# A change to a kernel

A Trainium2 kernel in raw Bass. Each change is traced through the code before it is run; then its result is given, and at the end why.

## The inputs

From the reference program:

~~~python
D_MODEL = 2048
BATCH = 1
SEQ = 256
DEPTH = 1
CHUNK = 64
D_MIX = D_MODEL
D_A = D_MIX // 2
D_B = D_MIX // 4
D_C = D_MIX - D_A - D_B
CONV_A = 3
GMLP_BLOCK = 128
HEADS_B = 4
HEAD_DIM_B = D_B // HEADS_B
CONV_C = 31
D_IN = 3 * D_A + 2 * D_B + 2 * D_C
N_EXPERTS = 32
N_GROUPS = 8
EXPERTS_PER_GROUP = N_EXPERTS // N_GROUPS
TOP_K = 2
D_EXPERT = D_MODEL // 4
MOE_BLOCK = 256
LN_EPS = 1e-5
DEEPNORM_ALPHA = (2 * DEPTH) ** 0.25
DEEPNORM_BETA = (8 * DEPTH) ** -0.25
kernel_name = "hybrid_conv_gmlp_conformer_grouped_moe_deepnorm"
_drawn_inputs = setup_inputs
def setup_inputs(seed: int = 0) -> dict:
    key = jax.random.key(seed)
    ks = jax.random.split(key, 24)
    L, D, E, F = DEPTH, D_MODEL, N_EXPERTS, D_EXPERT
    nrm = lambda k, shape, scale: jax.random.normal(k, shape, jnp.float32) * scale
    return {
        "x": nrm(ks[0], (BATCH, SEQ, D), 1.0),
        "ln_in_g": 1.0 + nrm(ks[1], (D,), 0.02),
        "ln_in_b": nrm(ks[2], (D,), 0.02),
        "w_in": nrm(ks[3], (L, D, D_IN), D ** -0.5),
        "conv_a": nrm(ks[4], (L, CONV_A, D_A), CONV_A ** -0.5),
        "gate_ws": nrm(ks[5], (L, HEADS_B, GMLP_BLOCK, GMLP_BLOCK), GMLP_BLOCK ** -0.5),
        "gate_bs": 1.0 + nrm(ks[6], (L, HEADS_B, GMLP_BLOCK), 0.1),
        "ln_v_g": 1.0 + nrm(ks[7], (L, D_B), 0.02),
        "ln_v_b": nrm(ks[8], (L, D_B), 0.02),
        "conv_c": nrm(ks[9], (L, CONV_C, D_C), CONV_C ** -0.5),
        "conv_c_b": nrm(ks[10], (L, D_C), 0.02),
        "ln_c_g": 1.0 + nrm(ks[11], (L, D_C), 0.02),
        "ln_c_b": nrm(ks[12], (L, D_C), 0.02),
        "w_out": nrm(ks[13], (L, D_MIX, D), DEEPNORM_BETA * D_MIX ** -0.5),
        "ln1_g": 1.0 + nrm(ks[14], (L, D), 0.02),
        "ln1_b": nrm(ks[15], (L, D), 0.02),
        "w_router": nrm(ks[16], (D, E), D ** -0.5),
        "b_router": nrm(ks[17], (E,), 0.01),
        "w1": nrm(ks[18], (L, E, D, F), D ** -0.5),
        "w3": nrm(ks[19], (L, E, D, F), D ** -0.5),
        "w2": nrm(ks[20], (L, E, F, D), DEEPNORM_BETA * F ** -0.5),
        "ln2_g": 1.0 + nrm(ks[21], (L, D), 0.02),
        "ln2_b": nrm(ks[22], (L, D), 0.02),
    }
def setup_inputs(seed=0):
    import zlib
    import numpy as np
    out = dict(_drawn_inputs(seed))
    spreads = {}
    factors = {'ln_v_g': 8.0,
     'ln_v_b': 14.447,
     'conv_c_b': 3.38,
     'ln_c_g': 13.762,
     'ln_c_b': 8.0,
     'ln2_g': 7.641,
     'ln2_b': 7.818}
    for name, (base, spread) in spreads.items():
        noise = np.random.default_rng([zlib.crc32(name.encode()), seed]).standard_normal(out[name].shape)
        drawn = base * np.exp(spread * noise) if base else spread * noise
        out[name] = __import__('jax').numpy.asarray(drawn.astype(out[name].dtype))
    for name, factor in factors.items():
        out[name] = (out[name] * factor).astype(out[name].dtype)
    return out
~~~

## The kernel

This version passes the check below. Parts that the changes do not touch are left out, as marked.

~~~python
from contextlib import ExitStack
import concourse.bass as bass
from concourse import mybir
P = 128
F32 = mybir.dt.float32
F32R = mybir.dt.float32r
I32 = mybir.dt.int32
ALU = mybir.AluOpType
ACT = mybir.ActivationFunctionType
AX_X = mybir.AxisListType.X
EPS = 1e-5
ALPHA = 2.0 ** 0.25
FAR = 1e30
def hybrid_layer(nc, x, ln_in_g, ln_in_b, w_in, conv_a, gate_ws, gate_bs, ln_v_g, ln_v_b,
                 conv_c, conv_c_b, ln_c_g, ln_c_b, w_out, ln1_g, ln1_b, w_router, b_router,
                 w1, w3, w2, ln2_g, ln2_b, out):
    _, SEQ, D = x.shape
    TT = SEQ // P
    KT = D // P
    TAPS_A, D_A = conv_a.shape[1:]
    TAPS_C, D_C = conv_c.shape[1:]
# ... lines 22 to 24 left out
    E = w_router.shape[1]
    FE = w1.shape[3]
    FT = FE // P
    CW = 512
    CT = CW // P
    NG, GE = 8, 4
    CAP = 64
    BLOCKS = SEQ // CAP
    PAIRS = E // 2
    NC = D // CW
    N_IN = w_in.shape[2] // CW
    N_OUT = NC
    N_MIX = N_IN + N_OUT
    STEP_UNITS = 12
    SLOTS = 8
# ... lines 40 to 46 stand in the diff
    assert TT == 2 and BLK == P and D_A == 2 * CW and D_B == D_C == CW and HEADS == CT
    assert TWO * STEP_UNITS % SLOTS == 0 and PAIRS % TWO == 0
    UNIT = 4
    UNITS = KT // UNIT
    U_LEN = UNIT * CW
    UNIT_FLOATS = 2 * U_LEN
    assert UNIT_FLOATS == HALF * CW == TT * D
# ... lines 54 to 62 left out
    in_cols = [CA0, CG0, V0, U0] + [c + h * CW for h in range(2) for c in (C0, XA0, B0)]
    N_FIRST = 4
    assert len(in_cols) == N_IN
    with ExitStack() as ctx:
        def sb(name, shape, dt=F32):
            return ctx.enter_context(nc.sbuf_tensor(name, shape, dt))
        def sem(name):
            return ctx.enter_context(nc.semaphore(name))
# ... lines 71 to 73 left out
        ring = sb("ring", [P, SLOTS - 2, UNIT_FLOATS])
        slot0 = sb("slot0", [P, UNIT_FLOATS])
        area_a = sb("area_a", [P, TT, D])
# ... lines 77 to 82 left out
        psum = ctx.enter_context(nc.psum_tensor("psum", [P, 8, CW], F32))
        raw_bytes = 4 * 2 * UNIT_FLOATS
        w_high = [nc.alloc_sbuf_tensor_at(f"w_high{b}", [P, UNIT, CW], F32R, offset=ring_at + raw_bytes + 4 * U_LEN * b)
                  for b in range(SPLITS)]
        w_low = [nc.alloc_sbuf_tensor_at(f"w_low{q}", [P, UNIT, CW], F32R, offset=ring_at + 4 * U_LEN * q)
# ... lines 88 to 90 left out
        assert raw_bytes + 4 * (U_LEN * SPLITS + KT * SEQ) <= 4 * 5 * UNIT_FLOATS
# ... lines 92 to 94 left out
        flat_a = area_a[:].rearrange("p t d -> p (t d)")
# ... lines 96 to 106 left out
        at = 0
        smalls = []
        for parts, width in ((CT, PAD_C + SEQ), (CT, PAD_A + SEQ), (1, CW), (CT, ROWS), (HEADS, BLK), (HEADS, BLK),
                             (1, P)):
            smalls.append(slot0[:, at:at + parts * width].rearrange("p (c s) -> p c s", c=parts))
            at += parts * width
        assert at <= UNIT_FLOATS
# ... lines 114 to 121 left out
        before = sb("before", [P, P])
        slot_no = sb("slot_no", [P, 2 * TT, CAP])
# ... lines 124 to 131 left out
        c_rstd = sb("c_rstd", [P, 2, SEQ])
        rank = sb("rank", [P, TT, (BLOCKS + 1) * E])
        gate = sb("gate", [P, TT, (BLOCKS + 1) * E])
        one_hot = sb("one_hot", [P, 2, TT, 2 * CAP])
# ... lines 136 to 139 left out
        y_sb = flat_d[:, 0:NC * CW].rearrange("p (b d) -> p b d", b=NC)
        y_high, y_low = (nc.alloc_sbuf_tensor_at(f"y_{name}", [P, 2, CW], F32R, offset=d_at + 4 * 2 * CW * i)
                         for i, name in enumerate(("high", "low")))
        silu_h, hidden, hidden_2, rt_2 = (flat_d[:, n * CW:(n + 1) * CW] for n in (4, 5, 6, 7))
# ... lines 144 to 146 left out
        router_w = sb("router_w", [P, 2 * KT * E])
        w_rt, w_scaled = (router_w[:, n * KT * E:(n + 1) * KT * E].rearrange("p (k e) -> p k e", k=KT)
                          for n in range(2))
        w_sums, logit_rows = (one_hot[:, 1, t, 0:2 * E].rearrange("p (r e) -> p r e", r=2) for t in range(2))
        logit_bias = one_hot[:, 0].rearrange("p t s -> p (t s)")[:, 0:TT * E]
# ... lines 152 to 157 stand in the diff
        s_brt = sem("router_shift_loaded")
        s_rt, s_g2, s_gain = sem("router_weights_loaded"), sem("ln2_rows_loaded"), sem("gain_loaded")
        s_x = [sem(f"x_loaded{t}") for t in range(TT)]
        s_small, s_ws, s_g, s_vrow, s_out = (
            sem(n) for n in ("rows_loaded", "ws_loaded", "ln_rows_loaded", "v_rows_loaded", "stored"))
        raw_loaded = [sem(f"raw_unit_loaded{i}") for i in range(UNITS)]
        s_ln, ln_turned, ln_chan_ready = sem("ln_rows_loaded_small"), sem("ln_rows_turned"), sem("ln_chan_ready")
        h_cm_ready = [sem(f"h_channel_major_ready{i}") for i in range(2)]
# ... lines 166 to 172 stand in the diff
        high_ready, low_ready = sem("high_ready"), sem("low_ready")
        in_high, in_low = sem("in_high_ready"), sem("in_low_ready")
        consts = sem("consts_ready")
        units_done = sem("units_done")
        experts_done = sem("expert_units_done")
# ... lines 178 to 181 left out
        scale_ready, normed, stats_done = sem("norm_scale_ready"), sem("normed"), sem("stats_done")
# ... lines 183 to 187 left out
        x1_ready, rows_scaled = sem("scaled_x1_ready"), sem("ln1_rows_scaled")
# ... lines 189 to 199 left out
        gather_ready, gather_drained = sem("gather_ready"), sem("gather_drained")
        silu_ready, hidden_ready = sem("silu_ready"), sem("hidden_ready")
        ht_ready, ht_drained = sem("hidden_t_ready"), sem("hidden_t_drained")
        gt_ready, gt_drained = sem("onehot_t_ready"), sem("onehot_t_drained")
        y_ready, y_drained = sem("y_ready"), sem("y_drained")
# ... lines 205 to 221 stand in the diff
            b = 2 * (n % 3)
            return psum[:, b:b + 2, :]
        def channel_psum(n):
            return chunk_psum(n).rearrange("p b (c s) -> p (b c) s", s=SEQ)
        def spread(row):
            return row.partition_broadcast(P)
        def group_of(g, t):
            half, r = divmod(g, 2)
            rows_of = area_a[:, t, half * D // 2:(half + 1) * D // 2].rearrange("p (s k) -> p k s", s=P)
            return (area_b[:, t, g * CW:(g + 1) * CW].rearrange("p (k s) -> p k s", k=UNIT),
                    rows_of[:, r * UNIT:(r + 1) * UNIT])
        block = ctx.enter_context(nc.Block())
        @block.sync
        def _(sp):
            for t in range(TT):
                sp.dma_start(area_a[:, t, :], x[0, t * P:(t + 1) * P, :]).then_inc(s_x[t], 16)
# ... lines 238 to 241 left out
            def half_matrix(j, pair):
                part, i = divmod(j, 2)
                return (w1, w3, w2)[part // 2][0, 2 * pair + i].rearrange("(h p r) d -> h p (r d)", h=2, p=P)[part % 2]
            def load_small():
# ... lines 246 to 248 left out
                for h in range(2):
                    sp.dma_start(rows[ROW_A + h * TAPS_A:ROW_A + (h + 1) * TAPS_A, :],
                                 conv_a[0][:, h * CW:(h + 1) * CW]).then_inc(s_small, 16)
# ... lines 252 to 254 left out
            def load_norm_rows():
# ... lines 256 to 258 left out
                sp.wait_ge(w_sums_ready, 1)
                for r, src in enumerate((ln1_g[0], ln1_b[0])):
                    sp.dma_start(rows_1[r * NC:(r + 1) * NC, :],
# ... lines 262 to 268 stand in the diff
                if n < N_IN:
                    src = w_in[0][:, in_cols[n]:in_cols[n] + CW]
                else:
                    src = w_out[0][:, (n - N_IN) * CW:(n - N_IN + 1) * CW]
# ... lines 273 to 281 left out
                if u in ahead:
                    load_quarter(*ahead[u])
# ... lines 284 to 290 left out
            def load_expert_unit(m, j, pair):
                sp.dma_start(slots[slot_of(m)], half_matrix(j, pair)).then_inc(loaded[slot_of(m)], 16)
            def load_again(n, j, pair):
                sp.dma_start(slots[n % SLOTS], half_matrix(j, pair)).then_inc(loaded_again[n % SLOTS], 16)
            def last_unit_used(j):
                sp.wait_ge(experts_done, (STEP_UNITS - 1) * (PAIRS - 2) + 2 * UNITS + j // 2 * 2 + 2)
            def unit_used(it, j, r=1):
                if j < STEP_UNITS - 2 or r == 0:
                    sp.wait_ge(experts_done, (STEP_UNITS - 1) * it + j // 2 * 2 + r + 1)
# ... lines 300 to 316 stand in the diff
                    for m in both:
                        load_quarter(m, r)
            LAST = N_HALVES - 2 * SLOTS
            for m in range(SPLIT_FILLS, LAST):
                unit_used((m - SLOTS) // STEP_UNITS, (m - SLOTS) % STEP_UNITS)
                load_expert_unit(m, m % STEP_UNITS, m // STEP_UNITS)
            for j in range(SLOTS - 2):
                unit_used(PAIRS - 2, j)
                load_expert_unit(LAST + j, j, PAIRS - 1)
            def load_pair(m, j, pair):
                for r in range(2):
                    for i in range(2):
                        sp.dma_start(quarter_of(m + i, r), half_matrix(j + i, pair)[:, r * D:(r + 1) * D]).then_inc(
                            loaded[slot_of(m + i)] if r == 0 else second_rows[(m - LATE) // 2], 16)
            unit_used(PAIRS - 2, SLOTS - 2)
            load_pair(LATE, SLOTS - 2, PAIRS - 1)
            for j in range(0, SLOTS // 2, 2):
                last_unit_used(j)
                load_pair(LAST + SLOTS + j, SLOTS + j, PAIRS - 2)
            def load_columns(m, at, i, f, first, end, signal):
                rows_of = w2[0, E - 2 + i].rearrange("(h p r) d -> h p r d", h=2, p=P)[f // 2][:, f % 2]
                width = (end - first) * CW
                sp.dma_start(slots[slot_of(m)][:, at * width:(at + 1) * width], rows_of[:, first * CW:end * CW]).then_inc(signal, 16)
            last_unit_used(SLOTS - 4)
# ... lines 341 to 343 left out
            last_unit_used(SLOTS - 2)
# ... lines 345 to 353 left out
            with sp.If(more > 0):
                sp.wait_ge(y_ready, NC * PAIRS)
                with sp.Fori(1, BLOCKS) as b:
                    with sp.Fori(0, PAIRS // TWO) as i2:
                        for n in range(TWO * STEP_UNITS):
                            s, j = divmod(n + STEP_UNITS - SLOTS, STEP_UNITS)
                            unit_used(PAIRS * b + TWO * i2 + (s - 1), j)
                            load_again(n, n % STEP_UNITS, TWO * i2 + n // STEP_UNITS)
# ... lines 362 to 368 left out
            for t in range(TT):
                for h in range(2):
                    sp.wait_ge(y_out, 2 * t + h + 1)
                    cols = slice(h * D // 2, (h + 1) * D // 2)
                    sp.dma_start(out[0, t * P:(t + 1) * P, cols], area_b[:, t, cols]).then_inc(s_out, 16)
            sp.wait_ge(s_out, 16 * 2 * TT)
        @block.gpsimd
        def _(pool):
# ... lines 377 to 383 left out
            nc.gpsimd.iota(slot_no[:], pattern=[[0, 2 * TT], [1, CAP]], base=1, channel_multiplier=0,
# ... lines 385 to 391 left out
            def input_low(k):
                pool.wait_ge(in_high, TT * k + 1)
                tiles = slice(4 * k, 4 * k + 4)
# ... lines 395 to 400 left out
            nc.gpsimd.tensor_scalar(rows_1, rows_1, ALPHA, None, ALU.mult).then_inc(rows_scaled, 1)
        CONSTS = 9
        @block.tensor
        def _(pe):
# ... lines 405 to 414 left out
            pe.wait_ge(s_ln, 16 * 2)
            pe.transpose(psum[:, 7, 0:2 * KT], ln_rows, ident[0:2 * KT, 0:2 * KT]).then_inc(ln_turned, 1)
            def keep_clock(n, bank):
# ... lines 418 to 426 stand in the diff
                return w_high[u % SPLITS], w_low[u % UNITS]
            def channels(n, after=()):
                after = dict(after)
# ... lines 430 to 448 left out
            def tokens(n, after=()):
# ... lines 450 to 453 left out
                for q in range(UNITS):
# ... lines 455 to 460 left out
                    if by_tile:
                        order.sort(key=lambda at: at[1])
# ... lines 463 to 514 left out
            def turn_sums(c):
# ... lines 516 to 521 left out
                for t in range(TT):
# ... lines 523 to 528 left out
                    for j in range(CT):
                        at = c * CW + j * P
                        mm = pe.transpose(psum[:, 6 + t, j * P:(j + 1) * P], area_a[:, t, at:at + P], ident[:])
# ... lines 532 to 546 left out
            def logits_rest():
                for t in range(TT):
                    pe.wait_ge(r_kept, TT * (NC - 1) + t + 1)
                    for k in range(KT - CT, KT):
                        mm = pe.matmul(psum[:, 5, t * E:(t + 1) * E], area_d[:, k, t * P:(t + 1) * P],
# ... lines 552 to 570 stand in the diff
            tokens(N_IN + 2, {1: [(turn_sums, 1)], 2: [(logits_part, 0)]})
            tokens(N_IN + 3, {0: [(logits_part, 1)], 1: [(turn_sums, 2)], 2: [(logits_part, 2)]})
            turn_sums(3)
            logits_rest()
            pe.wait_ge(logits_fixed, 1)
            keep_clock(7, 4)
# ... lines 577 to 586 left out
                                       area_b[:, t, (4 * g + j) * P:(4 * g + j + 1) * P],
                                       one_hot[:, b, t, :], start=t == 0, stop=t == TT - 1)
                mm.then_inc(gather_ready, 1)
            def arrived(m):
# ... lines 591 to 598 stand in the diff
                    pe.wait_ge(second_rows[(m - LATE) // 2], 16 * 2)
                return [[quarter_of(n, r) for r in range(2)] for n in pair]
            def arrived_again(i2, n):
                fills = TWO * STEP_UNITS // SLOTS
                pair = (n // 2 * 2, n // 2 * 2 + 1)
                if n % 2 == 0:
                    for one in pair:
                        pe.wait_ge(loaded_again[one % SLOTS], 16 * fills * (i2 - PAIRS // TWO) + 16 * (one // SLOTS + 1))
                return [[slots[one % SLOTS][:, r * D:(r + 1) * D] for r in range(2)] for one in pair]
            def combine(it, c):
                if c == 0:
                    pe.wait_ge(gt_drained, it + 1)
                    pe.wait_ge(y_drained, NC * it + 2)
                else:
                    pe.wait_ge(y_drained, NC * it + c + 1)
                    pe.wait_ge(comb_added, NC * it + c)
# ... lines 615 to 617 left out
                mm.then_inc(comb_ready, 1)
            def combine_apart(it, c):
                if c == 0:
                    pe.wait_ge(gt_drained, PAIRS)
                    pe.wait_ge(ht_drained, PAIRS)
                pe.wait_ge(y_drained, NC * it + c + 1)
                pe.wait_ge(comb_added, NC * it + c - 1)
# ... lines 625 to 629 left out
                mm.then_inc(comb_ready, 1)
            def slot_gates(it, b):
                pe.wait_ge(gather_drained, 4 * it + 2)
                pe.wait_ge(gates_done, 1)
                for t in range(TT):
# ... lines 635 to 641 stand in the diff
                    w = [half[j % 2].rearrange("p (k f) -> p k f", f=CW) for half in halves_of(j)]
                    for k in range(UNIT):
                        kk = UNIT * (j % UNITS) + k
                        for i in range(2):
                            mm = pe.matmul(psum[i * CAP:(i + 1) * CAP, j // UNITS, :],
                                           gathered[:, kk, i * CAP:(i + 1) * CAP], w[i][:, k, :],
                                           start=kk == 0, stop=kk == KT - 1)
                    mm.then_inc(experts_done, 1)
# ... lines 650 to 667 stand in the diff
                gather(it + 1, 1 - s, 1)
            def turn_hidden(it, s):
                pe.wait_ge(hidden_ready, it + 1)
                for f in range(FT):
# ... lines 672 to 676 left out
            def hidden_rows(f, halves):
                w = [half[f % 2].rearrange("p (c d) -> p c d", c=NC) for half in halves]
                for c in range(NC):
                    for i in range(2):
                        mm = pe.matmul(psum[i * CAP:(i + 1) * CAP, 4 + c, :],
                                       hidden_t[:, f, i * CAP:(i + 1) * CAP], w[i][:, c, :],
                                       start=f == 0, stop=f == FT - 1)
                    if f == FT - 1:
                        mm.then_inc(y_ready, 1)
                if f < FT - 1:
# ... lines 687 to 705 stand in the diff
                unit_products(it, s, lambda j: arrived_again(i2, STEP_UNITS * s + j), False)
                gather_ahead(it, s)
                turn_hidden(it, s)
                pe.wait_ge(ht_drained, it + 1)
                for f in range(FT):
                    hidden_rows(f, arrived_again(i2, STEP_UNITS * s + 2 * UNITS + f))
                for c in range(NC):
                    combine(it, c)
            def last_rows(f, c, halves, signal):
                pe.wait_ge(signal[f], 16 * 2)
                for i in range(2):
                    mm = pe.matmul(psum[i * CAP:(i + 1) * CAP, 4 + c, :], hidden_t_2[:, f, i * CAP:(i + 1) * CAP],
# ... lines 718 to 720 left out
                elif c == 0:
                    mm.then_inc(experts_done, 1)
            def last_two_steps():
                a, b = PAIRS - 2, PAIRS - 1
                start = STEP_UNITS * a
                unit_products(a, a % TWO, lambda j: arrived(start + j), True)
# ... lines 727 to 729 left out
                unit_products(b, b % TWO, lambda j: arrived(start + 2 * UNITS + j), False)
                pe.wait_ge(comb_added, NC * a)
                for f in range(FT):
                    hidden_rows(f, arrived(start + 4 * UNITS + f))
# ... lines 734 to 737 left out
                wide = [slots[slot_of(STEP_UNITS * PAIRS - 4 + i)].rearrange("p (f c d) -> p f c d", f=FT, c=2) for i in range(2)]
                narrow = [slots[slot_of(STEP_UNITS * PAIRS - 4 + c)].rearrange("p (i f d) -> p i f d", i=2, f=FT) for c in range(2, NC)]
                for f in range(FT):
                    for c in range(2):
                        if f == 0:
                            pe.wait_ge(y_drained, NC * b + c - 3)
# ... lines 744 to 746 left out
                for f in range(FT):
                    if f == 0:
                        pe.wait_ge(y_drained, NC * b)
# ... lines 750 to 758 left out
            for g in range(2):
                pe.wait_ge(normed, 2 * TT + TT * (g + 1))
# ... lines 761 to 766 left out
            with pe.If(more > 0):
                pe.wait_ge(onehot_ready, PAIRS + 1)
                pe.wait_ge(ht_drained, PAIRS)
                pe.wait_ge(gt_drained, PAIRS)
                pe.wait_ge(comb_added, NC * PAIRS)
# ... lines 772 to 780 left out
        def _(act):
# ... lines 782 to 784 left out
            def normalise_tile(t):
                act.wait_ge(scale_ready, t + 1)
                for h in range(2):
                    cols = slice(h * D // 2, (h + 1) * D // 2)
                    act.activation(area_b[:, t, cols], area_a[:, t, cols], ACT.Identity,
                                   scale=rstd[:, t, 2:3], bias=rstd[:, t, 3:4]).then_inc(normed, 1)
            def normalise_group(g):
                for t in range(TT):
                    dst, src = group_of(g, t)
                    act.activation(dst, src, ACT.Identity,
                                   scale=rstd[:, t, 2:3], bias=rstd[:, t, 3:4]).then_inc(normed, 1)
# ... lines 796 to 802 left out
            def input_plain(g):
                t, k = divmod(4 * g, KT)
                act.wait_ge(extra_ready, g + 1)
                for j in range(4):
                    ins = act.activation(area_d[:, k + j, t * P:(t + 1) * P], psum[:, g, j * P:(j + 1) * P],
                                         ACT.Identity, scale=ln_chan[:, 0, k + j:k + j + 1],
                                         bias=ln_chan[:, 1, k + j:k + j + 1])
                ins.then_inc(h_cm_ready[1], 1)
            def input_high(g):
                t, k = divmod(4 * g, KT)
                e, n = brought[g]
                act.wait_ge(h_cm_ready[e], n + 1)
                at = slice(k, k + 4), slice(t * P, (t + 1) * P)
                act.activation(in_part[0][:, at[0], at[1]], area_d[:, at[0], at[1]], ACT.Copy).then_inc(in_high, 1)
# ... lines 817 to 887 left out
            for u in range(1, N_UNITS):
# ... lines 889 to 896 left out
                if u == 9 * UNITS + 1:
                    act.wait_ge(c_varused, 1)
                    act.activation(c_rstd[:, 1, :], c_rstd[:, 0, :], ACT.Sqrt).then_inc(root_ready, 1)
# ... lines 900 to 928 left out
            def keep_gathered(it, groups):
                for g in groups:
                    act.wait_ge(gather_ready, 4 * it + g + 1)
                    for k in range(4 * g, 4 * g + 4):
                        ins = act.activation(gathered[:, k, :], psum[:, 2 + g % 2, k % 4 * P:(k % 4 + 1) * P],
                                             ACT.Identity, scale=gain[:, 0, k:k + 1], bias=gain[:, 1, k:k + 1])
                    ins.then_inc(gather_drained, 1)
            def keep_y_high(it, c, close=False):
                act.wait_ge(y_ready, NC * it + c + 1)
                if c >= 2 or close:
                    act.wait_ge(comb_ready, NC * it + c - 1)
                act.activation(y_high[:, c % 2, :], psum[:, 4 + c, :], ACT.Copy).then_inc(y_high_ready, 1)
            def keep_slot_gates(it):
                act.wait_ge(slot_gates_ready, it + 1)
                act.activation(slot_gate[0:CAP], psum[0:CAP, 3, 0:1], ACT.Copy)
                act.activation(slot_gate[CAP:P], psum[CAP:P, 3, 1:2], ACT.Copy).then_inc(slot_gates_kept, 1)
            def keep_turned(it, hidden_to, one_hot_to):
# ... lines 946 to 949 left out
                act.activation(one_hot_to[:], psum[:, 1, 0:TT * P].rearrange("p (t s) -> p t s", t=TT),
                               ACT.Copy).then_inc(gt_drained, 1)
            def step(it, behind):
# ... lines 953 to 960 left out
                act.wait_ge(experts_done, (STEP_UNITS - 1) * it + UNITS)
# ... lines 962 to 965 left out
            def last_step():
# ... lines 967 to 969 left out
                act.wait_ge(experts_done, (STEP_UNITS - 1) * (it - 1) + 3 * UNITS)
# ... lines 971 to 994 left out
        def _(dve):
            v = nc.vector
            steps = [0]
            def link(ins):
                steps[0] += 1
                ins.then_inc(dve_step, 1)
                dve.wait_ge(dve_step, steps[0])
            def variance(t):
                v.tensor_scalar(rstd[:, t, 0], mv[:, t, 1], EPS, None, ALU.add).then_inc(var_ready, 1)
# ... lines 1004 to 1006 left out
            def norm_scale(n, one):
                inverse_root(n, one)
                v.scalar_tensor_tensor(out=rstd[:, one, 3], in0=mv[:, one, 0], scalar=-1.0, in1=rstd[:, one, 2],
                                       op0=ALU.mult, op1=ALU.mult).then_inc(scale_ready, one.stop - one.start)
            def scale_shift(t, h):
                dve.wait_ge(s_g, 32)
                cols = slice(h * D // 2, (h + 1) * D // 2)
                dst = area_b[:, t, cols]
                dve.wait_ge(normed, 2 * t + h + 1)
                link(v.tensor_tensor(dst, dst, area_g[:, 0, cols], ALU.mult))
                v.tensor_tensor(dst, dst, area_g[:, 1, cols], ALU.add).then_inc(h0_ready, 1)
# ... lines 1018 to 1032 left out
            def input_plain(g):
                t, k = divmod(4 * g, KT)
                dve.wait_ge(extra_ready, g + 1)
                for j in range(4):
                    ins = v.tensor_scalar(area_d[:, k + j, t * P:(t + 1) * P],
                                          psum[:, g, j * P:(j + 1) * P], ln_chan[:, 0, k + j:k + j + 1],
                                          ln_chan[:, 1, k + j:k + j + 1], ALU.mult, ALU.add)
                ins.then_inc(h_cm_ready[0], 1)
# ... lines 1041 to 1061 left out
            def conv_c_taps(first, end):
                for k in range(first, end):
                    for c in range(CT):
# ... lines 1065 to 1068 left out
                        if k == 0:
                            ins = v.tensor_scalar(yc[:, c, :], src, tap, chan[:, c, TAPS_C:TAPS_C + 1],
                                                  ALU.mult, ALU.add)
                        else:
                            ins = v.scalar_tensor_tensor(out=yc[:, c, :], in0=src, scalar=tap, in1=yc[:, c, :],
                                                         op0=ALU.mult, op1=ALU.add)
                        ins.then_inc(conv_c_step, 1)
# ... lines 1076 to 1082 left out
            def v_normalise():
# ... lines 1084 to 1086 left out
                v.tensor_scalar(v_tm[:, 1, :], v_ps[:, 1, :], mv[:, 1, 0:1], rstd[:, 1, 2:3],
                                ALU.subtract, ALU.mult).then_inc(drained[2], 1)
# ... lines 1089 to 1091 left out
                v.tensor_tensor(v_tm, v_tm, v_rows[:, 1:2, :].to_broadcast([P, TT, CW]),
                                ALU.add).then_inc(vn_ready, 1)
            def gate_b():
# ... lines 1095 to 1097 left out
                v.tensor_tensor(work[:, :, P:SEQ], z[:, :, P:SEQ], gate_shift, ALU.add).then_inc(z_used, 1)
                dve.wait_ge(z_used, 1)
                dve.wait_ge(drained[0], 2)
                v.tensor_tensor(area_d[:, 8:12, :], work, u_cm, ALU.mult).then_inc(y_b_done, 1)
            def norm_c_difference():
# ... lines 1103 to 1105 left out
                v.tensor_tensor(sigm, yc, yc, ALU.mult).then_inc(c_sq, 1)
            def norm_c():
                dve.wait_ge(c_var, 1)
                v.tensor_scalar(c_rstd[:, 0, :], psum[:, 7, 0:SEQ], EPS, None, ALU.add).then_inc(c_varused, 1)
                dve.wait_ge(root_ready, 4)
                link(v.reciprocal(c_rstd[:, 0, :], c_rstd[:, 1, :]))
                v.tensor_tensor(yc, yc, c_rstd[:, 0:1, :].to_broadcast([P, CT, SEQ]), ALU.mult).then_inc(c_norm, 1)
            def router_weights():
# ... lines 1114 to 1119 left out
                v.tensor_reduce(w_sums[:, 1, :], w_rt.rearrange("p k e -> p e k"), AX_X,
                                ALU.add).then_inc(w_sums_ready, 1)
            def gated_input(a):
# ... lines 1123 to 1125 left out
                v.tensor_tensor(gated_x[:, :, PAD_A:], plain, channel_psum(n + 1), ALU.mult).then_inc(drained[2], 1)
                dve.wait_ge(drained[2], 2 + a)
                dve.wait_ge(y_b_done, 1)
            def conv_a_taps(a, begin, end):
                first = CT * TAPS_A * a
                for k in range(begin, end):
                    for c in range(CT):
                        if k >= 1:
                            dve.wait_ge(conv_step, first + (k - 1) * CT + c + 1)
                        tap = chan[:, c, ROW_A + TAPS_A * a + k:ROW_A + TAPS_A * a + k + 1]
                        src = gated_x[:, c, k:k + SEQ]
                        if k == 0:
                            ins = v.tensor_scalar(work[:, c, :], src, tap, None, ALU.mult)
                        else:
                            ins = v.scalar_tensor_tensor(out=work[:, c, :], in0=src, scalar=tap, in1=work[:, c, :],
                                                         op0=ALU.mult, op1=ALU.add)
                        ins.then_inc(conv_step, 1)
            def gate_a(a):
# ... lines 1144 to 1146 left out
                v.tensor_tensor(area_d[:, CT * a:CT * (a + 1), :], work, channel_psum(n),
                                ALU.mult).then_inc(drained[0], 1)
# ... lines 1149 to 1153 left out
            def residual(n):
                cols = slice((n - N_IN) * CW, (n - N_IN + 1) * CW)
                for t in range(TT):
# ... lines 1157 to 1160 left out
                    v.scalar_tensor_tensor(out=area_a[:, t, cols], in0=area_b[:, t, cols], scalar=ALPHA,
                                           in1=chunk_psum(n)[:, t, :], op0=ALU.mult, op1=ALU.add).then_inc(
# ... lines 1163 to 1258 left out
            for t in range(TT):
                ins = v.scalar_tensor_tensor(out=small[:, t * E:(t + 1) * E], in0=psum[:, 5, t * E:(t + 1) * E],
# ... lines 1261 to 1264 left out
            ins.then_inc(logits_fixed, 1)
# ... lines 1266 to 1270 left out
            NGT = TT * NG
            for e in range(GE):
# ... lines 1273 to 1275 left out
                if e > 0:
                    ins = v.tensor_tensor(beats[:, :, e, 0:e], s4[:, :, e:e + 1].to_broadcast([P, NGT, e]),
# ... lines 1278 to 1281 left out
            scores, first, scratch = (rt_2[:, 2 * TT * E + n * NGT:2 * TT * E + (n + 1) * NGT] for n in range(3))
# ... lines 1283 to 1289 left out
            link(v.tensor_reduce(best, c3, AX_X, ALU.max))
            link(v.tensor_tensor(d3, c3, by_tile, ALU.is_equal))
            v.scalar_tensor_tensor(out=g4(picks), in0=g4(wins), scalar=GE - 2.5,
                                   in1=first.unsqueeze(2).to_broadcast([P, NGT, GE]),
                                   op0=ALU.is_ge, op1=ALU.mult).then_inc(picks_ready, 1)
            def place(it, b):
                now = rank[:, :, bass.ds(2 * it, 2)].unsqueeze(3).to_broadcast([P, TT, 2, CAP])
# ... lines 1297 to 1301 left out
            link(v.scalar_tensor_tensor(out=rank[:, :, 0:E], in0=t2(psum[:, 1, 0:TT * E]), scalar=1.0, in1=t2(picks),
                                        op0=ALU.add, op1=ALU.mult))
            place(0, 0)
            for g in range(UNITS // 2, UNITS):
                for t in range(TT):
                    dst, src = group_of(g, t)
                    v.tensor_scalar(dst, src, rstd[:, t, 2:3], rstd[:, t, 3:4], ALU.mult, ALU.add).then_inc(
                        normed_late, 1)
            dve.wait_ge(normed_late, 2 * TT)
            link(v.tensor_reduce(best[:, 0:1], psum[:, 1, 2 * E:3 * E], AX_X, ALU.max))
            link(v.tensor_tensor(small, probs, picks, ALU.mult))
            v.tensor_scalar(overflow[:], best[:, 0:1], float(CAP), None, ALU.is_gt).then_inc(flag_ready, 1)
            dve.wait_ge(flag_ready, 1)
            link(v.tensor_reduce(best, t2(small), AX_X, ALU.add))
            link(v.reciprocal(best, best))
            for b in range(BLOCKS + 1):
                ins = v.tensor_tensor(gate[:, :, b * E:(b + 1) * E], t2(small),
                                      best.unsqueeze(2).to_broadcast([P, TT, E]), ALU.mult)
            ins.then_inc(gates_done, 1)
            for b in range(1, BLOCKS + 1):
                link(v.tensor_scalar(rank[:, :, b * E:(b + 1) * E], rank[:, :, 0:E], -1.0 * CAP * b, None, ALU.add))
            def place_ahead(it, s, behind):
                if behind:
                    dve.wait_ge(gt_ready, it)
                place(it + 1, 1 - s)
            def hide(it, last=False):
                dve.wait_ge(silu_ready, it + 1)
                dve.wait_ge(slot_gates_kept, it + 1)
                if last:
                    dve.wait_ge(experts_done, (STEP_UNITS - 1) * (it - 1) + 4 * UNITS)
                else:
                    dve.wait_ge(experts_done, (STEP_UNITS - 1) * it + 2 * UNITS)
                for h in range(2):
                    cols = slice(h * CW // 2, (h + 1) * CW // 2)
                    ins = v.scalar_tensor_tensor(out=hidden[:, cols].rearrange("p (r n) -> p n r", r=2),
                                                 in0=silu_h[:, cols].rearrange("p (n r) -> p n r", r=2),
                                                 scalar=slot_gate[:],
                                                 in1=psum[:, 1, cols].rearrange("p (n r) -> p n r", r=2),
                                                 op0=ALU.mult, op1=ALU.mult)
                ins.then_inc(hidden_ready, 1)
            def keep_y_low(it, c):
# ... lines 1343 to 1349 stand in the diff
                v.tensor_tensor(area_a[:, 1, cols], area_a[:, 1, cols], psum[:, at + 1, :],
                                ALU.add).then_inc(comb_added, 1)
                if done:
                    dve.wait_ge(comb_added, NC * it + c + 1)
                    v.bn_stats(stats[:, 0, c, :], area_a[:, 0, cols])
                    v.bn_stats(stats[:, 1, c, :], area_a[:, 1, cols]).then_inc(stats_done, 1)
            def add_last(c):
                dve.wait_ge(comb_ready, NC * (PAIRS - 1) + c + 1)
                cols = slice(c * CW, (c + 1) * CW)
                for t in range(TT):
                    v.tensor_tensor(area_a[:, t, cols], area_a[:, t, cols], psum[:, 2 * (c % 2) + t, :],
                                    ALU.add).then_inc(comb_added if t == TT - 1 else first_added, 1)
                dve.wait_ge(first_added, c + 1)
# ... lines 1363 to 1406 stand in the diff
                add_combined(PAIRS - 2, c, 2 * (c % 2))
                if c + 2 < NC:
                    keep_y_low(PAIRS - 2, c + 2)
# ... lines 1410 to 1415 left out
            with dve.If(more > 0):
# ... lines 1417 to 1422 left out
                with dve.Fori(PAIRS // TWO, BLOCKS * PAIRS // TWO) as i2:
                    for s in range(TWO):
# ... lines 1425 to 1427 left out
                        lows_and_adds(it, True)
# ... lines 1429 to 1434 left out
            for t in range(TT):
                link(v.bn_aggr(mv[:, t, :], stats[:, t]))
            variance(slice(0, TT))
            dve.wait_ge(s_g2, 16 * 2)
            for m in range(2 * TT):
                t, h = divmod(m, 2)
                cols = slice(h * D // 2, (h + 1) * D // 2)
                link(v.scalar_tensor_tensor(out=area_b[:, t, cols], in0=area_a[:, t, cols], scalar=mv[:, t, 0:1],
                                            in1=ln2_scale[:, cols], op0=ALU.subtract, op1=ALU.mult))
                if m == 0:
                    norm_scale(6, slice(0, TT))
                    dve.wait_ge(scale_ready, TT * 3)
                v.scalar_tensor_tensor(out=area_b[:, t, cols], in0=area_b[:, t, cols], scalar=rstd[:, t, 2:3],
                                       in1=ln2_shift[:, cols], op0=ALU.mult, op1=ALU.add).then_inc(y_out, 1)
# ... lines 1449 to 1467 left out
~~~

## The check

Each version is built for the chip and then run in the instruction-level simulator with its race detector on. The run must end, and the outputs must be finite and agree with the reference within bounds. A version can fail by a data race, a semaphore race, a deadlock, NaN or inf, wrong values, a read of memory that it has not written, or a refusal by the build. The simulator fills memory that was never written with NaN and refuses most reads of bytes that still belong to an earlier tile.

## Change 1, to the kernel above

~~~diff
--- before.py
+++ after.py
@@ -40,7 +40,8 @@
     TWO = 2
     HALF = KT // 2
     SPLIT_FILLS = 32
-    EXTRA = SLOTS
+    HELD = (STEP_UNITS - 2, STEP_UNITS - 1)
+    LATE_ROWS = 2
     ROW_A = TAPS_C + 3
     ROWS = ROW_A + 2 * TAPS_A
     PAD_A, PAD_C = TAPS_A - 1, TAPS_C - 1
@@ -152,6 +153,7 @@
         slots = [slot0[:], flat_g, ring[:, SLOTS - 3, :]] + [ring[:, i, :] for i in range(SLOTS - 3)]
         rows_1 = router_w[0:2 * NC, 0:CW]
         logit_part = c_rstd[:, 0, :]
+        scaled_row = c_rstd[:].rearrange("p r s -> p (r s)")
         gathered = area_c[:].rearrange("p k s -> p (k s)")[:, 0:KT * P].rearrange("p (k s) -> p k s", k=KT)
         hidden_t_2 = area_c[:].rearrange("p k s -> p (k s)")[:, KT * P:KT * P + CW].rearrange("p (f s) -> p f s", f=FT)
         one_hot_t_2 = nc.alloc_sbuf_tensor_at("one_hot_t_2", [P, TT, P], F32R, offset=c_at + 4 * (KT * P + CW))
@@ -166,7 +168,7 @@
         in_low_pool = sem("in_low_pool_ready")
         loaded = [sem(f"expert_half_loaded{i}") for i in range(SLOTS)]
         second_rows = [sem(f"late_second_quarters_loaded{i}") for i in range(3)]
-        extra_loaded = [sem(f"extra_half_loaded{i}") for i in range(2)]
+        held_loaded = [sem(f"held_half_loaded{i}") for i in range(2)]
         loaded_again = [sem(f"expert_half_loaded_again{i}") for i in range(SLOTS)]
         s_wide, s_third, s_tail = ([sem(f"last_{name}_columns_loaded{f}") for f in range(FT)]
                                    for name in ("wide", "third", "fourth"))
@@ -205,17 +207,17 @@
         comb_ready, comb_added = sem("combined_ready"), sem("combined_added")
         y_out, first_added = sem("y_out"), sem("last_combined_first_tile_added")
         def slot_of(m):
-            assert m not in (EXTRA, EXTRA + 1)
-            return m if m < EXTRA else (m - 2) % SLOTS
+            assert m not in HELD
+            return m % SLOTS if m < HELD[0] else (m - 2) % SLOTS
         LATE = STEP_UNITS * PAIRS - SLOTS - 2
         def arrivals(m):
             return 16 * sum(2 if i < SPLIT_FILLS else 1
-                            for i in range(m + 1) if i not in (EXTRA, EXTRA + 1) and slot_of(i) == slot_of(m))
-        SPREAD_BANKS = (0, 2, 6, 6)
+                            for i in range(m + 1) if i not in HELD and slot_of(i) == slot_of(m))
+        SPREAD_BANK = 6
         def quarter_of(m, r):
-            if m == EXTRA + 1:
+            if m == HELD[1]:
                 return flat_a[:, r * D:(r + 1) * D]
-            if m == EXTRA:
+            if m == HELD[0]:
                 return (flat_d[:, 0:D], area_c[:].rearrange("p k s -> p (k s)")[:, KT * P:KT * P + D])[r]
             return slots[slot_of(m)][:, r * D:(r + 1) * D]
         def chunk_psum(n):
@@ -262,7 +264,7 @@
                                  src.rearrange("(c w) -> c w", w=CW)).then_inc(s_rows, 16)
             def load_quarter(m, r):
                 sp.dma_start(quarter_of(m, r), half_matrix(m % STEP_UNITS, m // STEP_UNITS)[:, r * D:(r + 1) * D]).then_inc(
-                    extra_loaded[m - EXTRA] if m in (EXTRA, EXTRA + 1) else loaded[slot_of(m)], 16)
+                    held_loaded[HELD.index(m)] if m in HELD else loaded[slot_of(m)], 16)
             ahead = {UNITS * N_IN + 4 + i: at for i, at in enumerate(((2, 0), (2, 1), (7, 1), (0, 0), (0, 1), (1, 0), (1, 1)))}
             for u in range(N_UNITS):
                 n, q = divmod(u, UNITS)
@@ -300,17 +302,18 @@
                 else:
                     sp.wait_ge(y_ready, NC * it + NC)
             for freed, quarters in ((UNITS - 3, ((3, 0),)), (UNITS - 2, ((3, 1), (6, 0), (6, 1))),
-                                    (UNITS - 1, ((4, 0), (5, 0))), (UNITS, ((4, 1), (5, 1), (7, 0), (EXTRA, 0), (EXTRA, 1)))):
+                                    (UNITS - 1, ((4, 0), (5, 0))), (UNITS, ((4, 1), (5, 1), (7, 0), (HELD[0], 0), (HELD[0], 1)))):
                 sp.wait_ge(units_done, N_UNITS - UNITS + freed)
                 for m, r in quarters:
                     load_quarter(m, r)
             sp.wait_ge(normed, 2 * TT + UNITS // 2 * TT)
             sp.wait_ge(normed_late, 2 * TT)
             for r in range(2):
-                load_quarter(EXTRA + 1, r)
+                load_quarter(HELD[1], r)
             N_HALVES = PAIRS * STEP_UNITS
-            refills = [((m, m + 1), m - EXTRA - 2 if m < EXTRA + 2 + SLOTS else m - SLOTS)
-                       for m in range(EXTRA + 2, SPLIT_FILLS, 2)]
+            refills = [((m, m + 1), m - SLOTS) for m in range(SLOTS, HELD[0], 2)]
+            refills += [((m, m + 1), m - HELD[0]) for m in range(STEP_UNITS, SLOTS + STEP_UNITS, 2)]
+            refills += [((m, m + 1), m - SLOTS) for m in range(SLOTS + STEP_UNITS, SPLIT_FILLS, 2)]
             for both, held in refills:
                 for r in range(2):
                     unit_used(held // STEP_UNITS, held % STEP_UNITS, r)
@@ -418,9 +421,12 @@
                 for _ in range(n):
                     pe.matmul(psum[:, bank, 0:2 * TT * CAP], ones[:], slot_no[:].rearrange("p t s -> p (t s)"),
                               start=True, stop=True)
+            keep_clock(5, 4)
             turn_rows(normed, 0)
             pe.wait_ge(ln_chan_ready, 1)
             turn_rows(normed, 1)
+            pe.wait_ge(h_cm_ready[0], 1)
+            keep_clock(4, 0)
             def unit(u):
                 pe.wait_ge(high_ready, u + 1)
                 pe.wait_ge(low_ready, u + 1)
@@ -552,19 +558,13 @@
                                        w_scaled[:, k, :], start=False, stop=k == KT - 1, skip_group_check=True)
                 mm.then_inc(logits_ready, 1)
             def spread_rows(c):
-                b = SPREAD_BANKS[c]
-                if c == 0:
-                    pe.wait_ge(rows_scaled, 1)
-                    pe.wait_ge(gt_drained, 1)
-                elif c == 1:
-                    pe.wait_ge(gather_drained, 4 + UNITS // 2)
-                elif c == 2:
-                    pe.wait_ge(y_drained, NC)
-                else:
-                    pe.wait_ge(x1_ready, NC - 1)
+                pe.wait_ge(rows_scaled, 1)
+                pe.wait_ge(y_drained, NC * (LATE_ROWS + c))
+                if c > 0:
+                    pe.wait_ge(x1_ready, c)
                 for r in range(2):
                     one_row = ident[:, r * NC + c:r * NC + c + 1].to_broadcast([P, P])
-                    mm = pe.matmul(psum[:, b + r, :], one_row, router_w[:, 0:CW], start=True, stop=True)
+                    mm = pe.matmul(psum[:, SPREAD_BANK + r, :], one_row, router_w[:, 0:CW], start=True, stop=True)
                 mm.then_inc(rows_spread, 1)
             tokens(N_IN)
             tokens(N_IN + 1, {1: [(turn_sums, 0)]})
@@ -591,8 +591,8 @@
                 pair = (m // 2 * 2, m // 2 * 2 + 1)
                 if m % 2 == 0:
                     for n in pair:
-                        if n in (EXTRA, EXTRA + 1):
-                            pe.wait_ge(extra_loaded[n - EXTRA], 16 * 2)
+                        if n in HELD:
+                            pe.wait_ge(held_loaded[HELD.index(n)], 16 * 2)
                         else:
                             pe.wait_ge(loaded[slot_of(n)], arrivals(n))
                 elif LATE <= m < LATE + 6:
@@ -635,7 +635,7 @@
                     mm = pe.matmul(psum[:, 3, 0:2], one_hot[:, b, t, :], gate[:, t, bass.ds(2 * it, 2)],
                                    start=t == 0, stop=t == TT - 1)
                 mm.then_inc(slot_gates_ready, 1)
-            def unit_products(it, s, halves_of, behind, first=False, second=False):
+            def unit_products(it, s, halves_of, behind, first=False, row=None):
                 for j in range(2 * UNITS):
                     if j < UNITS:
                         pe.wait_ge(gather_drained, 4 * it + j + 1)
@@ -650,18 +650,17 @@
                     if j == 1:
                         if not first:
                             pe.wait_ge(gt_drained, it)
-                        if second:
-                            pe.wait_ge(x1_ready, 2)
                         slot_gates(it, s)
                         if first:
                             pe.wait_ge(normed_late, 2 * TT)
                         gather(it, s, 2)
+                    if j == (2 if first else 1):
                         pe.wait_ge(slot_gates_kept, it + 1)
                         gather(it, s, 3)
-                    if second and j in (4, 5):
-                        spread_rows(j - 2)
                     if behind and 2 <= j < 2 + NC:
                         combine(it - 1, j - 2)
+                    if row is not None and j == 1 + NC:
+                        spread_rows(row)
             def gather_ahead(it, s):
                 pe.wait_ge(onehot_ready, it + 2)
                 gather(it + 1, 1 - s, 0)
@@ -687,19 +686,17 @@
                     mm.then_inc(experts_done, 1)
             def step(it, first=False):
                 s = it % TWO
-                if it == 1:
-                    pe.wait_ge(x1_ready, 1)
-                unit_products(it, s, lambda j: arrived(STEP_UNITS * it + j), not first, first, it == 1)
+                row = it - LATE_ROWS if LATE_ROWS <= it < LATE_ROWS + NC else None
+                unit_products(it, s, lambda j: arrived(STEP_UNITS * it + j), not first, first, row)
                 gather_ahead(it, s)
                 turn_hidden(it, s)
                 pe.wait_ge(ht_drained, it + 1)
                 if not first:
                     pe.wait_ge(comb_added, NC * it)
+                if row is not None:
+                    pe.wait_ge(x1_ready, row + 1)
                 for f in range(FT):
                     hidden_rows(f, arrived(STEP_UNITS * it + 2 * UNITS + f))
-                    if first and f == 1:
-                        spread_rows(0)
-                        spread_rows(1)
             def step_again(i2, s):
                 it = TWO * i2 + s
                 pe.wait_ge(comb_added, NC * it)
@@ -1343,7 +1340,14 @@
                 dve.wait_ge(y_high_ready, NC * it + c + 1)
                 v.tensor_tensor(y_low[:, c % 2, :], psum[:, 4 + c, :], y_high[:, c % 2, :].bitcast(F32),
                                 ALU.subtract).then_inc(y_drained, 1)
+            def keep_combined(c, at):
+                dve.wait_ge(comb_ready, c + 1)
+                cols = slice(c * CW, (c + 1) * CW)
+                v.tensor_scalar(area_a[:, 0, cols], psum[:, at, :], 1.0, None, ALU.mult)
+                v.tensor_scalar(area_a[:, 1, cols], psum[:, at + 1, :], 1.0, None, ALU.mult).then_inc(comb_added, 1)
             def add_combined(it, c, at, done=False):
+                if isinstance(it, int) and it == 0:
+                    return keep_combined(c, at)
                 dve.wait_ge(comb_ready, NC * it + c + 1)
                 cols = slice(c * CW, (c + 1) * CW)
                 v.tensor_tensor(area_a[:, 0, cols], area_a[:, 0, cols], psum[:, at, :], ALU.add)
@@ -1363,44 +1367,39 @@
                 v.bn_stats(stats[:, 0, c, :], area_a[:, 0, cols])
                 dve.wait_ge(comb_added, NC * (PAIRS - 1) + c + 1)
                 v.bn_stats(stats[:, 1, c, :], area_a[:, 1, cols]).then_inc(stats_done, 1)
-            def lows_and_adds(it, done, first=False):
+            def lows_and_adds(it, done):
                 keep_y_low(it, 0)
                 keep_y_low(it, 1)
                 add_combined(it, 0, 4, done)
                 keep_y_low(it, 2)
                 add_combined(it, 1, 4, done)
                 keep_y_low(it, 3)
-                for c in range(2, NC):
-                    if first:
-                        scaled_x1(c)
-                    add_combined(it, c, 4, done)
+                add_combined(it, 2, 4, done)
+                add_combined(it, 3, 4, done)
             def scaled_x1(c):
                 dve.wait_ge(rows_spread, c + 1)
+                dve.wait_ge(normed, 2 * TT + UNITS // 2 * TT)
+                dve.wait_ge(comb_added, NC * (LATE_ROWS + c - 1) + c + 1)
                 half, part = divmod(c, 2)
                 def by_channel(ap):
                     return ap.rearrange("p (s q) -> p s q", q=2 * UNIT)
-                b = SPREAD_BANKS[c]
-                outs = [by_channel(area_a[:, t, c * CW:(c + 1) * CW]) for t in range(TT)]
                 for t in range(TT):
                     rows_of = area_b[:, t, half * D // 2:(half + 1) * D // 2].rearrange("p (q s) -> p s q", q=2 * UNIT)
-                    ins = v.tensor_tensor(outs[t], rows_of[:, part * CAP:(part + 1) * CAP], by_channel(psum[:, b, :]),
-                                          ALU.mult)
-                link(ins)
-                for t in range(TT):
-                    ins = v.tensor_tensor(outs[t], outs[t], by_channel(psum[:, b + 1, :]), ALU.add)
+                    link(v.tensor_tensor(by_channel(scaled_row), rows_of[:, part * CAP:(part + 1) * CAP],
+                                         by_channel(psum[:, SPREAD_BANK, :]), ALU.mult))
+                    cols = area_a[:, t, c * CW:(c + 1) * CW]
+                    link(v.tensor_tensor(cols, cols, scaled_row, ALU.add))
+                    ins = v.tensor_tensor(cols, cols, psum[:, SPREAD_BANK + 1, :], ALU.add)
                 ins.then_inc(x1_ready, 1)
                 dve.wait_ge(x1_ready, c + 1)
             for it in range(PAIRS):
                 if it < PAIRS - 1:
                     place_ahead(it, it % 2, it > 0)
                 if 0 < it < PAIRS - 1:
-                    lows_and_adds(it - 1, False, it == 1)
+                    lows_and_adds(it - 1, False)
+                    if LATE_ROWS <= it < LATE_ROWS + NC:
+                        scaled_x1(it - LATE_ROWS)
                 hide(it, it == PAIRS - 1)
-                if it == 0:
-                    dve.wait_ge(normed, 2 * TT + UNITS // 2 * TT)
-                    dve.wait_ge(experts_done, 2 * UNITS + 2)
-                    scaled_x1(0)
-                    scaled_x1(1)
             keep_y_low(PAIRS - 2, 0)
             keep_y_low(PAIRS - 2, 1)
             for c in range(NC):
~~~

### Trace

1. Hunks in order.
- `EXTRA` gives way to `HELD` = (10, 11) and `LATE_ROWS` = 2.
- `scaled_row`: `c_rstd` flattened to [128, 512].
- `extra_loaded` becomes `held_loaded`.
- `slot_of`, `arrivals`, `quarter_of` keyed on `HELD`; `SPREAD_BANK` = 6.
- `load_quarter` signal renamed.
- Early loads fetch halves 10, 11; `refills` rebuilt, halves 8, 9 are now refills.
- PE: `keep_clock(5, 4)`, a wait `h_cm_ready[0] >= 1`, `keep_clock(4, 0)`.
- `spread_rows`: banks 6, 7; waits `rows_scaled`, `y_drained`, `x1_ready`.
- `arrived` renamed.
- `unit_products` takes `row`; for `first`, gather 3 moves to j = 2; `spread_rows(row)` at j = 5.
- `step`: row = it − 2 for it 2..5; wait `x1_ready` before `hidden_rows`.
- DVE `keep_combined` overwrites `area_a` for it = 0.
- `scaled_x1` adds through `scaled_row`, run in DVE trips 2..5.

2. Slots. `half_matrix`: j 0..3 are w1, 4..7 w3, 8..11 w2. `slot_of`: 8→0, 9→1, 12→2, 13→3, 17→7, 18→0, 19→1, 20→2. Refill pairs: (8, 9) behind held 0; (12, 13) behind 2; (14, 15) behind 4; (16, 17) behind 6; (18, 19) behind 8; (20, 21) behind 12. Each is the previous tenant of the slot: slot 0 holds 0, 8, 18; slot 2 holds 2, 12, 20. For m ≥ 12 the map is (m − 2) % 8 as before, so the later loops with `m - SLOTS` still name the right tenant.

3. Waits of the refills. `experts_done` rises 8 times in `unit_products` and 3 times in `hidden_rows`, 11 per step. (8, 9): values 1, 2, after units j = 0, 1, which read quarter 0 and quarter 1 of halves 0, 1. (18, 19): j = 8 gives 9 and 10, after f = 0 and f = 1, the readers of halves 8, 9. (20, 21): 12 and 13. A cycle? PE needs halves 8, 9 at `hidden_rows(0)` of step 0; SP issues them after `normed`, `normed_late` and `experts_done` ≥ 2, none of which depends on `hidden_rows`. `arrivals(8)` counts halves 0 and 8, two quarters each, 64; half 8 is issued only after the PE has passed its wait of 32 for half 0, so no early completion fills that count.

4. Half 11 in `flat_a`. It is read at f = 2, 3 of step 0. `keep_combined(c)` overwrites those bytes after `comb_ready >= c + 1`, raised by `combine(0, c)` in step 1. The Trainium skill, "TensorE: Matmul & The Clock Gate", states that matmuls start and end in program order, so those reads are complete. The load still stands behind the unchanged `normed` and `normed_late` waits. Removing `experts_done >= 2 * UNITS + 2` costs nothing, since `comb_ready` is later.

5. Half 10 in `flat_d[:, 0:D]` and `area_c`. `y_high` and `y_low` sit in the first 2048 floats of `flat_d`, the quarter read at f = 2. `keep_y_high(0, c)` waits `y_ready`, raised at f = 3, after all f = 2 matmuls. `silu_h` starts at float 2048 and `hidden` at 2560, both outside it. The quarter in `area_c` (from KT·P) is shared with `hidden_t_2`, used only in the last steps.

6. `keep_clock(5, 4)` writes 256 columns of bank 4 right after the transpose into bank 7. It reads `ones` and `slot_no`, made by GpSimd; the wait on `consts` would lie in lines 405 to 414, left out. `turn_rows` is also left out, so which banks it fills is not printed. `input_plain(g)` reads bank g, and 4g/16 covers two tiles, so g runs 0..7; a later write of bank 4 by the PE follows in matmul order, and its reader waits `extra_ready`.

7. `keep_clock(4, 0)` writes bank 0, whose reader is `input_plain(0)`. The new wait is `h_cm_ready[0] >= 1`, the first DVE `input_plain`. Is that group 0? The table `brought` and the call order are left out; this cannot be closed from the printed lines. The next reader of bank 0 is `chunk_psum(0)`, after matmuls with their own start.

8. Gather 3 in step 0 at j = 2: it waits `slot_gates_kept >= 1`, and ACT raises that after `slot_gates_ready`, issued at j = 1. Unit j = 2 needs `gather_drained >= 3` (gather 2, issued at j = 1), unit j = 3 needs 4, issued at j = 2. No cycle.

9. `spread_rows(0)` in step 2, j = 5, writes banks 6, 7. Earlier writers: `hidden_rows` of step 1 (banks 4 + c). Readers: `keep_y_high(1, 2..3)` and `keep_y_low(1, 2..3)`. The wait `y_drained >= 8` is `keep_y_low(1, 3)`, itself behind `y_high_ready`. For c = 3: step 5, `y_drained >= 20`. `add_combined(..., 4)` reads banks 4, 5, so combine does not touch 6, 7 in these steps. DVE reaches `keep_y_low(1, 3)` before `add_combined(1, 2)`, needing only combines 0, 1, issued at j = 2, 3.

10. Bank 6, 7 reuse: `hidden_rows` in step it waits `x1_ready >= row + 1`, attached to the last DVE read of bank 7; the bank 6 reads are linked earlier. DVE runs `scaled_x1(row)` before `hide(it)`, needing `rows_spread` (j = 5) only; PE then waits `hidden_ready`. No cycle.

11. `scaled_x1(c)` against the adds. Trip it = 2 + c runs `add_combined(1 + c, ·)`, raising `comb_added` to 4(1 + c) + c' + 1. The wait is 4(c + 1) + c + 1: 5, 10, 15, 20, exactly the add on column block c. It is attached to the tile 1 add; the tile 0 add precedes it in the strict FIFO queue, and a linked multiply also lies between. Later adds stand behind `dve.wait_ge(x1_ready, c + 1)`. Within the loop, the multiply for t = 1 rewrites `scaled_row` after the linked add that read it. The final add for t = 0 has no link, but t = 1 touches other bytes and `x1_ready` follows.

12. `keep_combined` to `add_combined(1, c)`: same columns, read after write. `comb_ready` for combine(1, c) comes after the PE waited `comb_added >= 4` in step 1, which covers all four overwrites.

13. `scaled_row` aliases `c_rstd` and `logit_part`. Earlier users are the ACT Sqrt (ordered by `root_ready`), the DVE's `norm_c` and the router logits, all upstream of `onehot_ready` and step 2. It is written in full, 64 × 8, before it is read.

14. Values. `area_a` = combine 0, plus later combines, plus row·gain plus shift. The shift add uses plain views on both sides, matching the old pair of `by_channel` views. Each DVE instruction has one PSUM input, fp32. `area_b` is now read until trip 5; its printed later writer is the final norm, and `gather` only reads it, from another engine in SBUF. After `rows_scaled`, `router_w` stays unwritten in the printed lines.

15. Weighing. Slots, semaphore counts and bank reuse close on printed lines. The riskiest new access closed there is `spread_rows` into banks 6, 7, held by `y_drained >= NC * (LATE_ROWS + c)` and `x1_ready >= row + 1`. The open points are the two new `keep_clock` calls, whose deciding lines are left out; a fault there could appear as a race or as a read of memory not yet written. The forecast is a pass.

Verdict before the run: it passes the check (chance of passing: 70 in 100).

### Result

The version passed the check.

## Why change 1 passed

A near version deadlocked:

~~~text
DeadlockException: Deadlock detected!
simulate(): machine quiescent with 29 timeline(s) still parked — deadlock:
  core 0 I-267: parked on SemWait { wait: SyncWait { sync_type: semaphore, id: 160, ant_name: Some("expert_units_done"), wait_mode: sem_ge_imm, wait_value: Some(18), wait_reg: None }, receive_overhead_ns: 0 }
  core 0 I-3634: parked on SemWait { wait: SyncWait { sync_type: semaphore, id: 121, ant_name: Some("expert_half_loaded0"), wait_mode: sem_ge_imm, wait_value: Some(96), wait_reg: None }, receive_overhead_ns: 12 }
[cut]
~~~

From that version to this one:

~~~diff
--- before.py
+++ after.py
@@ -313,5 +313,5 @@
             N_HALVES = PAIRS * STEP_UNITS
             refills = [((m, m + 1), m - SLOTS) for m in range(SLOTS, HELD[0], 2)]
-            refills += [((m, m + 1), m - HELD[0]) for m in range(STEP_UNITS, SLOTS + HELD[0], 2)]
+            refills += [((m, m + 1), m - HELD[0]) for m in range(STEP_UNITS, SLOTS + STEP_UNITS, 2)]
             refills += [((m, m + 1), m - SLOTS) for m in range(SLOTS + STEP_UNITS, SPLIT_FILLS, 2)]
             for both, held in refills:
~~~

The most fragile place was the rebuilt `refills` list, which must load every half from 8 to 31 outside `HELD` exactly once, each behind its slot's previous tenant. The line `range(STEP_UNITS, SLOTS + STEP_UNITS, 2)` is range(12, 20, 2) and yields (12, 13) to (18, 19), meeting the third list, which starts at 20.

The near version ended at `SLOTS + HELD[0]` = 18, so halves 18 and 19 were never loaded. `slot_of(18)` is 0, and `arrivals(18)` counts halves 0, 8 and 18, two quarters each: 6 × 16 = 96. That is the wait of I-3634 on `expert_half_loaded0`, which stops at 64; it is likely the PE in `arrived`, at unit j = 6 of step 1. `expert_units_done` then stands at 11 + 6 = 17. I-267 waits for 18, likely SP in `unit_used`: for pair (26, 27), held = 18, so it = 1, j = 6, r = 0, and 11 + 6 + 0 + 1 = 18.

The rule comes from the code: `arrivals(m)` counts every fill of the slot up to and including half m, so each needs a matching load. A count that is never reached would hang a chip as well (not run).

The trace in hindsight. The forecast was right. Steps 2 and 3 decided it: they ran the refill list pair by pair, included (18, 19) behind held 8 with waits 9 and 10, and matched each pair to its slot's previous tenant; that is the pair the near version lost. Two steps misstate a detail, without effect on the result: step 10 says `scaled_x1` needs `rows_spread` only, but it also waits on `normed` and `comb_added`; step 14 gives each DVE instruction one PSUM input, but the add of `scaled_row` has none. Steps 6 and 7 rested on left-out lines (the `consts` wait, `turn_rows`, `brought`); step 13 leaned on unprinted users of `logit_part`. The pass shows the race detector flagged neither `keep_clock` call in the simulator; it settles nothing about the chip.

To carry over. When a refill schedule is rebuilt from several ranges, list the indices each range yields and check that they join without a gap, apart from halves loaded elsewhere (here `HELD`). Then check that every cumulative wait, such as `arrivals(m)`, is reached by loads that are actually issued.
